# A change to a kernel

A Trainium2 kernel in raw Bass. Each change is traced through the code before it is run; then its result is given, and at the end why.

## The inputs

From the reference program:

~~~python
D_MODEL = 1024
BATCH = 1
SEQ = 512
DEPTH = 1
CHUNK = 64
Q_BLOCK = 128
FOX_HEADS = 8
FOX_HEAD_DIM = 64
FOX_WIDTH = FOX_HEADS * FOX_HEAD_DIM
DIFF_HEADS = 4
DIFF_HALF_DIM = 64
DIFF_HEAD_DIM = 2 * DIFF_HALF_DIM
DIFF_WIDTH = DIFF_HEADS * DIFF_HEAD_DIM
MIX_WIDTH = FOX_WIDTH + DIFF_WIDTH
IN_COLS = 3 * FOX_WIDTH + FOX_HEADS + 3 * DIFF_WIDTH
PEER_HEADS = 8
PEER_N_KEYS = 128
PEER_N_EXPERTS = PEER_N_KEYS * PEER_N_KEYS
PEER_HALF_DIM = 128
PEER_QUERY_DIM = 2 * PEER_HALF_DIM
PEER_TOPK = 16
PEER_TOKEN_BLOCK = 128
RMS_EPS = 1e-6
kernel_name = "hybrid_fox_diffattn_peer_block"
_drawn_inputs = setup_inputs
def setup_inputs(seed: int = 0) -> dict:
    key = jax.random.key(seed)
    ks = jax.random.split(key, 17)
    f32 = jnp.float32
    n = lambda k, shape, sc: jax.random.normal(k, shape, f32) * sc
    return {
        "x": n(ks[0], (BATCH, SEQ, D_MODEL), 1.0),
        "norm1_g": 1.0 + n(ks[1], (DEPTH, D_MODEL), 0.02),
        "w_in": n(ks[2], (DEPTH, D_MODEL, IN_COLS), D_MODEL ** -0.5),
        "b_f": 2.5 + n(ks[3], (DEPTH, FOX_HEADS), 0.5),
        "lambda_q1": n(ks[4], (DEPTH, DIFF_HALF_DIM), 0.1),
        "lambda_k1": n(ks[5], (DEPTH, DIFF_HALF_DIM), 0.1),
        "lambda_q2": n(ks[6], (DEPTH, DIFF_HALF_DIM), 0.1),
        "lambda_k2": n(ks[7], (DEPTH, DIFF_HALF_DIM), 0.1),
        "subln_g": 1.0 + n(ks[8], (DEPTH, DIFF_HEAD_DIM), 0.02),
        "w_out": n(ks[9], (DEPTH, MIX_WIDTH, D_MODEL), MIX_WIDTH ** -0.5),
        "norm2_g": 1.0 + n(ks[10], (DEPTH, D_MODEL), 0.02),
        "peer_w_q": n(ks[11], (DEPTH, D_MODEL, PEER_HEADS * PEER_QUERY_DIM), D_MODEL ** -0.5),
        "peer_sub_keys": n(ks[12], (DEPTH, PEER_HEADS, 2, PEER_N_KEYS, PEER_HALF_DIM), PEER_HALF_DIM ** -0.5),
        "peer_u": n(ks[13], (DEPTH, PEER_N_EXPERTS, D_MODEL), D_MODEL ** -0.5),
        "peer_v": n(ks[14], (DEPTH, PEER_N_EXPERTS, D_MODEL), 0.5),
        "final_g": 1.0 + n(ks[15], (D_MODEL,), 0.02),
    }
def setup_inputs(seed=0):
    import zlib
    import numpy as np
    out = dict(_drawn_inputs(seed))
    spreads = {}
    factors = {}
    for name, (base, spread) in spreads.items():
        noise = np.random.default_rng([zlib.crc32(name.encode()), seed]).standard_normal(out[name].shape)
        drawn = base * np.exp(spread * noise) if base else spread * noise
        out[name] = __import__('jax').numpy.asarray(drawn.astype(out[name].dtype))
    for name, factor in factors.items():
        out[name] = (out[name] * factor).astype(out[name].dtype)
    return out
~~~

## The kernel

This version passes the check below. Parts that the changes do not touch are left out, as marked.

~~~python
import math
from contextlib import ExitStack
import concourse.bass as bass
from concourse import mybir
F32 = mybir.dt.float32
I32 = mybir.dt.int32
U32 = mybir.dt.uint32
ALU = mybir.AluOpType
ACT = mybir.ActivationFunctionType
AX = mybir.AxisListType.X
P = 128
HALF_BANK = 256
BANK = 512
EPS = 1e-6
BIG = 1e30
HUGE = 3e38
LAMBDA_INIT = 0.8 - 0.6 * math.exp(-0.3 * 0)
GROUPS = [[0], [1, 2, 3]]
HOSTS = 1
SHARE_ATTEND = [1.5, 2.2, 3.3, 4.4]
SHARE_ROWS = (3.6, 3.6)
SHARE_COLS = (1.0, 2.2)
EARLY_HEADS = 1
TURN_LAG, VALUES_LAG = 3, 4
COLS = 4
U_RING = 4
V_RING = 4
W_RING = 2
EARLY_PLACES = 6
EARLY_SLABS = 16
S_RING = 6
ROW_RING = 12
FOX = 512
def weight_slabs(w_in, w_out, peer_w_q, heads):
    def rows(a):
        return a.reshape(-1, P, a.shape[1]).transpose(1, 0, 2).reshape(P, -1)
    starts = [base + c for base in (0, FOX, 2 * FOX, 3 * FOX + heads, 4 * FOX + heads, 5 * FOX + heads)
              for c in range(0, FOX, HALF_BANK)]
    d = w_out.shape[0]
    return ([rows(w_in[:, c:c + HALF_BANK]) for c in starts]
            + [rows(w_out[r:r + BANK, c:c + BANK]) for r in range(0, d, BANK) for c in range(0, d, BANK)]
            + [rows(peer_w_q[:, c:c + HALF_BANK]) for c in range(0, peer_w_q.shape[1], HALF_BANK)]
            + [rows(w_in[:, 3 * FOX:3 * FOX + heads])])
def build(nc, x, x_cols, g1_cols, slabs, f_cols, b_f, lambda_q1, lambda_k1, lambda_q2, lambda_k2, subln_g,
          norm2_g, sub_cols, peer_u, peer_v, peer_uv, final_g, out):
    _, SEQ, D = x.shape
    KC = D // P
    FH = b_f.shape[1]
    HD = lambda_q1.shape[1]
    DH = subln_g.shape[1]
    NDH = D // 2 // DH
    FW = FH * HD
    TILES = SEQ // P
    K1 = P
    PH = sub_cols.shape[1] // (2 * P)
    TOPK = 16
    SLAB = HALF_BANK
    CHUNK = 64
    slopes = [2.0 ** (-8.0 * (i + 1) / NDH) for i in range(NDH)]
    HEADS = TILES * PH
# ... lines 61 to 66 left out
    N_IN, N_OUT = len(in_kinds), (D // BANK) ** 2
    ITEMS = FH + NDH
    MAPS = FH + 2 * NDH
    def maps_of(item):
        return [item] if item < FH else [FH + 2 * (item - FH), FH + 2 * (item - FH) + 1]
    def item_of(m):
        return m if m < FH else FH + (m - FH) // 2
    def items_of(half):
        return range(FH) if half == 0 else range(FH, ITEMS)
    def run_of(g, half):
        return [(t, it) for t in GROUPS[g] for it in items_of(half)]
    def steps_of(g, half):
        return len(run_of(g, half)) + VALUES_LAG
    def at_step(g, half, step):
        run = run_of(g, half)
        return run[step] if 0 <= step < len(run) else None
# ... lines 83 to 85 left out
    item_no = {ti: i for i, ti in enumerate(item_list)}
    map_list = [(t, m) for t, it in item_list for m in maps_of(it)]
    map_no = {tm: i for i, tm in enumerate(map_list)}
    def parts_of(g, s):
        return list(range(len(GROUPS[g]))) if in_rows(g, s) else [0, 1]
    def turned(g, s):
        return len(GROUPS[g]) == 1 and in_kinds[s][0] not in ("va", "vb")
    def in_rows(g, s):
        return in_kinds[s][0] in ("va", "vb") or turned(g, s)
    def projections(g, lo, hi):
        ps = []
        for s in range(lo, hi):
            ps += [("project", g, s, q) for q in parts_of(g, s)]
            if s > 0 and turned(g, s - 1) and s > lo:
                ps += [("turn", g, s - 1)]
        assert not turned(g, hi - 1)
        return ps
# ... lines 103 to 117 left out
    def woven(a, b):
        def placed(ps):
            total, at, out = sum(share(p) for p in ps), 0.0, []
            for p in ps:
                at += share(p)
                out.append((at / total, p))
            return out
        return [p for _, p in sorted(placed(a) + placed(b), key=lambda x: x[0])]
    def normed(g, t):
        return [("norm1", g, t), ("xT", g, t)]
# ... lines 128 to 136 left out
        def over(t, half):
            return len(items_of(half)) * (tiles.index(t) + 1) - 1 + VALUES_LAG
# ... lines 139 to 170 left out
    GRP = TOPK // COLS
    SLOTS = HOSTS * PH * GRP
    GAPS = 2 * COLS + 1
# ... lines 174 to 176 left out
    AFTER = [[] for _ in range(SLOTS * GAPS)]
# ... lines 178 to 184 left out
    ORDER = BEFORE + [p for ps in AFTER for p in ps]
    MM = []
# ... lines 187 to 223 left out
    def mm_done(name):
        return mm_no[name] + 1
    ON_SCALAR = ("project", "turn", "mixT", "hT", "query", "keys")
    with ExitStack() as ctx:
        def sb(name, shape, dt=F32):
            return ctx.enter_context(nc.sbuf_tensor(name, shape, dt))
        def sem(name):
            return ctx.enter_context(nc.semaphore(name))
# ... lines 232 to 246 left out
        xs = sb("xs", [P, D])
        hn = sb("hn", [P, D])
        fin = sb("fin", [P, D])
# ... lines 250 to 253 left out
        pT = map_mem[:, S_RING * SEQ:4 * D].rearrange("p (s n) -> p s n", s=2)
# ... lines 255 to 257 left out
        gfb = sb("gfb", [P, D])
# ... lines 259 to 261 left out
        ident = sb("ident", [P, P])
        diag = sb("diag", [P, COLS, P])
# ... lines 264 to 271 left out
        eps = sb("eps", [P, 1])
# ... lines 273 to 276 left out
        stat = sb("stat", [P, 16])
# ... lines 278 to 300 left out
        fin_inv = sb("fin_inv", [P, 1])
        gsum = sb("gsum", [P, 1])
        gate = sb("gate", [P, 2, TOPK])
        hid = sb("hid", [P, 2, TOPK])
        gel = sb("gel", [P, 2, TOPK])
        coef = sb("coef", [P, 2, TOPK])
# ... lines 307 to 317 left out
        EARLY_ROWS, FREED_ROWS = 4, 8
        assert len(row_mem) == ROW_RING
        def bank(name):
            return ctx.enter_context(nc.psum_tensor(name, [P, BANK], F32))
        acc = [bank("acc0"), bank("acc1")]
        mm = [bank("mm0"), bank("mm1"), acc[0]]
        sc_b = [bank("sc0"), bank("sc1"), acc[1]]
        tr_b = bank("tr")
# ... lines 326 to 350 left out
        tr_full, tr_drained = sem("tr_full"), sem("tr_drained")
        pv_done = sem("pv_done")
# ... lines 353 to 357 left out
        row_in = [sem(f"row_in{i}") for i in range(ROW_RING)]
        dot_done = sem("dot_done")
        gelu_done = sem("gelu_done")
        coef_done = sem("coef_done")
        diag_done = sem("diag_done")
        v_used = sem("v_used")
        acc_drained = sem("acc_drained")
        fin_step = sem("fin_step")
        fin_root = sem("fin_root")
        hn_ready = sem("hn_ready")
        out_done = sem("out_done")
        def emptied(name):
            scalar = name[0] in ON_SCALAR
            count = sum((u[0] in ON_SCALAR) == scalar for u in MM[:mm_no[name] + 1])
            return (mm_copied if scalar else mm_drained), count
        def slab_place(n):
            if n < EARLY_SLABS:
                return n % EARLY_PLACES, n - EARLY_PLACES
            early = [m for m in range(EARLY_SLABS) if m % EARLY_PLACES == n % W_RING]
            return n % W_RING, n - W_RING if n >= EARLY_SLABS + W_RING else early[-1]
        def slab_count(n):
            return 1 + (slab_count(slab_place(n)[1]) if slab_place(n)[1] >= 0 else 0)
        def slab_view(n, sl):
            w = slab_mem[slab_place(n)[0]]
            if N_IN <= sl < N_IN + N_OUT:
                return w.rearrange("p (c n) -> p c n", n=BANK)
            return w.rearrange("p (c n) -> p c n", c=KC)
        HOSTED = HOSTS * PH * TOPK
        def row_place(n, c):
            i = TOPK * n + c - HOSTED
            return i % ROW_RING, i // ROW_RING + 1
        def u_row(n, c):
            return row_mem[row_place(n, c)[0]][:, 0:D]
        def v_row(n, c):
            return row_mem[row_place(n, c)[0]][:, D:2 * D]
        def pieces_in(n, grp, gap):
            return AFTER[(n * GRP + grp) * GAPS + gap]
        TK = 28
        TK_IDX = 25
        TK_NEG = 26
        PARTS = 9
        FIN = 3
# ... lines 400 to 402 left out
        def _(sp):
            sp.dma_start(g1c[:, :], g1_cols).then_inc(g1_in, 16)
            sp.dma_start(xs[:, :], x_cols).then_inc(xt_in, 16)
            def load_slab(n):
                g, sl = slab_order[n]
                place, before = slab_place(n)
                if before >= 0:
                    sp.wait_ge(mm_full, slab_last_use[slab_order[before]] + 1)
                sp.dma_start(slab_mem[place], slabs[sl]).then_inc(slab_in[place], 16)
            load_slab(0)
            sp.dma_start(h[:, 0, :], x[0, 0:P, :]).then_inc(x_in[0], 16)
            for n in range(1, EARLY_PLACES - 1):
                load_slab(n)
            sp.dma_start(wf[:, :, :].rearrange("p c n -> p (c n)"), f_cols).then_inc(consts_in, 16)
            sp.dma_start(bf[:, :], b_f.rearrange("a p -> p a")).then_inc(consts_in, 16)
            for i, v in enumerate((lambda_q1, lambda_q2, lambda_k1, lambda_k2)):
                sp.dma_start(lam_in[:, i, :], v).then_inc(consts_in, 16)
            sp.dma_start(sub_c[:, :], subln_g.rearrange("a p -> p a")).then_inc(consts_in, 16)
            for n in range(EARLY_PLACES - 1, N_IN):
                load_slab(n)
            sp.dma_start(g2b[:, :], norm2_g.broadcast_to([P, D])).then_inc(gains_in, 16)
            sp.dma_start(subkT[:, :, :].rearrange("p c n -> p (c n)"), sub_cols).then_inc(subk_in, 16)
            for n in range(N_IN, N_IN + N_OUT + 2):
                load_slab(n)
            for t in range(1, TILES):
                sp.dma_start(h[:, t, :], x[0, t * P:(t + 1) * P, :]).then_inc(x_in[t], 16)
            sp.dma_start(gfb[:, :], final_g.rearrange("(a n) -> a n", a=1).broadcast_to([P, D])).then_inc(out_done, 16)
            for n in range(N_IN + N_OUT + 2, len(slab_order)):
                load_slab(n)
            with sp.Fori(0, TILES) as t:
                sp.wait_ge(fin_step, FIN * t + FIN)
                sp.dma_start(out[0, bass.ds(t * P, P), :], fin[:, :]).then_inc(out_done, 16)
            sp.wait_ge(out_done, 16 * (TILES + 1))
        @block.gpsimd
        def _(pool):
            nc.gpsimd.memset(ident[:, :], 0.0).then_inc(pool_const, 1)
            nc.gpsimd.memset(causal[:, :], 0.0).then_inc(pool_const, 1)
            nc.gpsimd.iota(fin[:, 0:SEQ].bitcast(I32), pattern=[[1, SEQ]], base=-(SEQ - P), channel_multiplier=-1).then_inc(pool_const, 1)
            nc.gpsimd.iota(iota_i[:, :], pattern=[[1, TOPK]], base=0, channel_multiplier=0).then_inc(pool_const, 1)
            pool.wait_ge(pool_const, 4)
            nc.gpsimd.affine_select(out=ident[:, :], in_=ident[:, :], compare_op=ALU.not_equal, fill=1.0,
                                    base=0, pattern=[[-1, P]], channel_multiplier=1).then_inc(pool_const, 1)
            nc.gpsimd.affine_select(out=causal[:, SEQ - P:SEQ], in_=causal[:, SEQ - P:SEQ], compare_op=ALU.is_ge, fill=-BIG,
                                    base=0, pattern=[[-1, P]], channel_multiplier=1).then_inc(pool_const, 1)
            def gather_u(n, c):
                if n or c >= U_RING:
                    pool.wait_ge(dot_done, TOPK * n + c + 1 - U_RING)
                nc.gpsimd.indirect_dma_start(
                    out=u_ring[:, c % U_RING, :], out_offset=None, in_=peer_u[0],
                    in_offset=bass.IndirectOffsetOnAxis(ap=eidx[n % 3][:, c:c + 1], axis=0)).then_inc(u_in[c % U_RING], 16)
            def gather_v(n, c):
                if n or c >= V_RING:
                    pool.wait_ge(v_used, TOPK * n + c + 1 - V_RING)
                nc.gpsimd.indirect_dma_start(
                    out=v_ring[:, c % V_RING, :], out_offset=None, in_=peer_v[0],
                    in_offset=bass.IndirectOffsetOnAxis(ap=eidx[n % 3][:, c:c + 1], axis=0)).then_inc(v_in[c % V_RING], 16)
            def gather_row(n, c):
                place, lap = row_place(n, c)
                if lap > 1:
                    pool.wait_ge(v_used, TOPK * n + c + 1 - ROW_RING)
                elif place == EARLY_ROWS:
                    pool.wait_ge(dot_done, HOSTED)
                    pool.wait_ge(v_used, HOSTED)
                elif place == FREED_ROWS:
                    pool.wait_ge(mm_full, len(MM))
                nc.gpsimd.indirect_dma_start(
                    out=row_mem[place], out_offset=None, in_=peer_uv,
                    in_offset=bass.IndirectOffsetOnAxis(ap=eidx[n % 3][:, c:c + 1], axis=0)).then_inc(row_in[place], 16)
            def numbers_of(n):
                pool.wait_ge(topk_step, TK * n + TK_IDX)
            numbers_of(0)
            for c in range(COLS):
                gather_u(0, c)
            for n in range(PH * HOSTS):
                for c in range(TOPK):
                    ahead = TOPK * n + c + COLS
                    if ahead < HOSTED:
                        if ahead % TOPK == 0:
                            numbers_of(n + 1)
                        gather_u(ahead // TOPK, ahead % TOPK)
                    gather_v(n, c)
            for n in range(PH * HOSTS, HEADS):
                numbers_of(n)
                for c in range(TOPK):
                    gather_row(n, c)
        @block.tensor
        def _(pe):
            def mm_bank(name):
                n = mm_no[name]
                if n >= len(mm):
                    pe.wait_ge(*emptied(MM[n - len(mm)]))
                return mm[n % len(mm)]
            def transposes(name, src):
                b = mm_bank(name)
                for j in range(4):
                    last = nc.tensor.transpose(b[:, j * P:(j + 1) * P], src(j), ident[:, :])
                last.then_inc(mm_full, 1)
            def slab(g, sl):
                n = slab_order.index((g, sl))
                pe.wait_ge(slab_in[slab_place(n)[0]], 16 * slab_count(n))
                return slab_view(n, sl)
            def rows_out(name, j, w):
                bk = mm_bank(name)
                for c in range(KC):
                    if name[1:3] == (0, 0) and c % 4 == 0:
                        pe.wait_ge(xt_ready, c // 4 + 1)
                    last = nc.tensor.matmul(bk[:, 0:SLAB], actT[:, c, j * P:(j + 1) * P], w[:, c, :],
                                            start=(c == 0), stop=(c == KC - 1))
                last.then_inc(mm_full, 1)
            def cols_out(name, n, w, q):
                bk = mm_bank(name)
                for c in range(KC):
                    last = nc.tensor.matmul(bk[:, 0:n], w[:, c, q * P:(q + 1) * P], actT[:, c, 0:n],
                                            start=(c == 0), stop=(c == KC - 1))
                last.then_inc(mm_full, 1)
            def turn(name, at):
                bk = mm_bank(name)
                for q in range(2):
                    last = nc.tensor.transpose(bk[:, q * P:(q + 1) * P], staged[:, at, q * P:(q + 1) * P], ident[:, :])
                last.then_inc(mm_full, 1)
# ... lines 523 to 602 left out
            def attend(g, half, step):
                if step == 0:
                    pe.wait_ge(*emptied(("project", g, N_IN // 2 * (half + 1) - 1, len(GROUPS[g]) - 1)))
                if half == 0:
                    scores(g, half, step)
                    turned_map(g, half, step)
                else:
                    turned_map(g, half, step)
                    scores(g, half, step)
                values(g, half, step)
# ... lines 613 to 632 left out
            def turned_map(g, half, step):
                if at_step(g, half, step - TURN_LAG):
                    t, it = at_step(g, half, step - TURN_LAG)
                    k = item_no[(t, it)]
                    if it < FH:
                        pe.wait_ge(exp_done, map_no[(t, it)] + 1)
                    else:
                        pe.wait_ge(comb_done, NDH * t + it - FH + 1)
                    if k >= 1:
                        pe.wait_ge(tr_drained, k)
                    slot = map_no[(t, maps_of(it)[0])] % S_RING
                    for q in range(t + 1):
                        last = nc.tensor.transpose(tr_b[:, q * P:(q + 1) * P], s_maps[:, slot, q * P:(q + 1) * P], ident[:, :])
                    last.then_inc(tr_full, 1)
            def values(g, half, step):
                if at_step(g, half, step - VALUES_LAG):
                    t, it = at_step(g, half, step - VALUES_LAG)
                    k = item_no[(t, it)]
                    pe.wait_ge(tr_drained, k + 1)
                    if it == items_of(half)[0] and half_no[(t, half)] > 0:
                        pe.wait_ge(o_drained, half_no[(t, half)])
                    w = HD if it < FH else DH
                    col = HD * it if it < FH else DH * (it - FH)
                    vcol = col if it < FH else FW + col
                    for q in range(t + 1):
                        last = nc.tensor.matmul(o_b[:, col:col + w], pT[:, k % 2, q * P:(q + 1) * P], v_all[:, q, vcol:vcol + w],
                                                start=(q == 0), stop=(q == t))
                    last.then_inc(pv_done, 1)
            def peer_group(n, g0):
                for c in range(g0, g0 + COLS):
                    if n % PH == 0 and c == 0:
                        pe.wait_ge(acc_drained, 2 * (n // PH))
                    place, lap = row_place(n, c)
                    pe.wait_ge(row_in[place], 16 * lap)
                    pe.wait_ge(diag_done, TOPK * n + c + 1 - HOSTED)
                    for half in range(2):
                        last = nc.tensor.matmul(acc[half][:, :], diag[:, c % COLS, :], v_row(n, c)[:, half * BANK:(half + 1) * BANK],
                                                start=(n % PH == 0 and c == 0), stop=(n % PH == PH - 1 and c == TOPK - 1))
                    last.then_inc(v_used, 1)
            pe.wait_ge(pool_const, 6)
            for p_ in BEFORE:
                piece(*p_)
            for tile in range(HOSTS):
                for n in range(PH * tile, PH * tile + PH):
                    for grp in range(GRP):
                        for gap in range(GAPS):
                            for p_ in pieces_in(n, grp, gap):
# ... lines 680 to 684 left out
        def _(act):
            asked = [0]
            given = [0]
            def mm_wait(name):
                act.wait_ge(mm_full, mm_done(name))
                return mm[mm_no[name] % len(mm)]
            def four(b):
                return b[:, :].rearrange("p (c n) -> p c n", c=4)
            def root(dst, src, scale, count=None):
                asked[0] += 1
                given[0] += 1
                act.wait_ge(norm_ask, asked[0])
                nc.scalar.activation(dst, src, ACT.Sqrt, scale=scale, bias=eps[:, 0:1]).then_inc(act_norm, 1)
            def norm_rows(kind, t, st):
                if xs_prev.get((kind, t)) is not None:
                    act.wait_ge(mm_full, mm_done(xs_prev[(kind, t)]))
                if xs_no.get((kind, t), 0) > 1:
                    act.wait_ge(xs_ready, xs_no[(kind, t)] - 1)
                nc.scalar.activation(xs[:, :] if t or kind != "norm1" else hn[:, :], h[:, t, :], ACT.Square,
                                     accum_out=stat[:, st:st + 1]).then_inc(squared, 1)
                act.wait_ge(squared, squares[(kind, t)])
                nc.scalar.activation(stat[:, st + 1:st + 2], stat[:, st:st + 1], ACT.Sqrt, scale=1.0 / D,
                                     bias=eps[:, 0:1]).then_inc(act_norm, 1)
                given[0] += 1
            def query_scale(knd, ch):
                return HD ** -0.5 if knd == "qa" else -(HD ** -0.5) / slopes[ch - KC // 2]
            def piece(kind, *p):
# ... lines 712 to 765 left out
                elif kind == "query":
# ... lines 767 to 769 left out
                    if len(GROUPS[g]) > 1:
                        nc.scalar.activation(qyT[:, c2 % 3, 0:n], bk[:, 0:n], ACT.Copy).then_inc(mm_copied, 1)
                    elif c2 % 2 == 0:
                        nc.scalar.activation(staged[:, c2 // 2 % 2, :], bk[:, 0:SLAB], ACT.Copy).then_inc(mm_copied, 1)
                    else:
                        for q in range(2):
                            last = nc.scalar.activation(qyT[:, (c2 - 1 + q) % 3, 0:n], bk[:, q * P:(q + 1) * P], ACT.Copy)
                        last.then_inc(mm_copied, 1)
                elif kind == "keys":
                    g, hd = p
                    for t in GROUPS[g]:
                        bk = mm_wait(("keys", hd, t))
                        nc.scalar.activation(key_sc[:, PH * t + hd, :], bk[:, 0:2 * K1], ACT.Copy).then_inc(mm_copied, 1)
                elif kind == "lambda":
                    asked[0] += 1
                    given[0] += 1
                    act.wait_ge(norm_ask, asked[0])
                    nc.scalar.activation(lam_s[0:1, 2:4], lam_s[0:1, 0:2], ACT.Exp).then_inc(act_norm, 1)
                elif kind == "forget":
                    n = P * len(GROUPS[p[0]])
                    asked[0] += 1
                    act.wait_ge(norm_ask, asked[0])
                    nc.scalar.activation(e_f[:, 0:n], e_f[:, 0:n], ACT.Exp, scale=-1.0).then_inc(act_norm, 1)
                    given[0] += 2
                    act.wait_ge(act_norm, given[0] - 1)
                    nc.scalar.activation(e_f[:, 0:n], e_f[:, 0:n], ACT.Ln, bias=1.0).then_inc(act_norm, 1)
                elif kind == "attend":
                    g, half, step = p
                    if at_step(g, half, step - TURN_LAG):
                        t, it = at_step(g, half, step - TURN_LAG)
                        k, nk = item_no[(t, it)], P * (t + 1)
                        act.wait_ge(tr_full, k + 1)
                        if k >= 2:
                            act.wait_ge(pv_done, k - 1)
                        nc.scalar.activation(pT[:, k % 2, 0:nk], tr_b[:, 0:nk], ACT.Copy).then_inc(tr_drained, 1)
                    if at_step(g, half, step):
                        t, it = at_step(g, half, step)
                        for m in maps_of(it):
                            k = map_no[(t, m)]
                            act.wait_ge(sc_drained, k + 1)
                            s = s_maps[:, k % S_RING, 0:P * (t + 1)]
                            nc.scalar.activation(s, s, ACT.Exp, scale=-1.0, bias=negmax[t % 2][:, m:m + 1],
                                                 accum_out=rowsum[t % 2][:, m:m + 1]).then_inc(exp_done, 1)
            def gate_exp(n):
                act.wait_ge(topk_step, TK * n + TK_NEG)
                nc.scalar.activation(gexp[:, :], top_v[:, :], ACT.Exp, bias=gneg[:, 0:1], accum_out=gsum[:, 0:1]).then_inc(gexp_done, 1)
            def gelu(n, par, g0):
                act.wait_ge(dot_done, TOPK * n + g0 + COLS)
                nc.scalar.activation(gel[:, par, g0:g0 + COLS], hid[:, par, g0:g0 + COLS], ACT.Gelu).then_inc(gelu_done, 1)
            def peer_group(n, par, g0):
                gelu(n, par, g0)
                act.wait_ge(coef_done, GRP * n + g0 // COLS + 1)
                for c in range(COLS):
                    act.wait_ge(v_used, TOPK * n + g0 + c + 1 - COLS)
                    nc.scalar.activation(diag[:, c, :], ident[:, :], ACT.Copy,
                                         scale=coef[:, par, g0 + c:g0 + c + 1]).then_inc(diag_done, 1)
            def fin_rt(t):
                act.wait_ge(fin_step, FIN * t + 1)
                nc.scalar.activation(stat[:, 7:8], stat[:, 6:7], ACT.Sqrt, scale=1.0 / D, bias=eps[:, 0:1]).then_inc(fin_root, 1)
            act.wait_ge(eps_ready, 1)
            nc.scalar.activation(fin_inv[:, :], eps[:, :], ACT.Sqrt)
            act.wait_ge(pool_const, 6)
            for p_ in BEFORE:
                piece(*p_)
            gate_exp(0)
            for tile in range(HOSTS):
# ... lines 836 to 839 left out
                                gelu(n, n % 2, grp * COLS)
                            for p_ in pieces_in(n, grp, gap):
                                piece(*p_)
                        if tile and n == PH * tile and grp == 0:
                            fin_rt(tile - 1)
                        if grp == 2:
                            gate_exp(n + 1)
            for n in range(PH * HOSTS, HEADS):
                for grp in range(GRP):
                    peer_group(n, n % 2, grp * COLS)
                    if n % PH == 0 and grp == 0:
                        fin_rt(n // PH - 1)
                    if grp == 2 and n + 1 < HEADS:
                        gate_exp(n + 1)
            fin_rt(TILES - 1)
        @block.vector
        def _(dve):
            chain = [0]
            rooted = [0]
            handed = [0]
            def link(ins):
                chain[0] += 1
                ins.then_inc(dve_chain, 1)
                dve.wait_ge(dve_chain, chain[0])
            def from_act(ins, steps=1):
                ins.then_inc(norm_ask, 1)
                rooted[0] += steps
                dve.wait_ge(act_norm, rooted[0])
            def mm_wait(name):
                dve.wait_ge(mm_full, mm_done(name))
                return mm[mm_no[name] % len(mm)]
            def four(b):
                return b[:, :].rearrange("p (c n) -> p c n", c=4)
            def half_of(odd):
                return ident[0:FH, 0:FH].rearrange("p (a b) -> p a b", b=2)[:, :, odd]
            def norm_root():
                rooted[0] += 1
                dve.wait_ge(act_norm, rooted[0])
# ... lines 878 to 1012 left out
            def after_topk(n, k):
                dve.wait_ge(topk_step, TK * n + k)
            def topk_first(n, par):
                dve.wait_ge(*emptied(("keys", n % PH, n // PH)))
                def after(k):
                    after_topk(n, k)
                s1 = [key_sc[:, n, 0:K1], key_sc[:, n, K1:2 * K1]]
                for q in range(2):
                    nc.vector.max(tk_v[:, q, 0:8], s1[q]).then_inc(topk_step, 1)
                for q in range(2):
                    after(q + 1)
                    nc.vector.match_replace(tk_w[:, q, :], tk_v[:, q, 0:8], s1[q], -HUGE).then_inc(topk_step, 1)
                for q in range(2):
                    nc.vector.max_index(tk_i[:, q, 0:8], tk_v[:, q, 0:8], s1[q]).then_inc(topk_step, 1)
                for q in range(2):
                    after(q + 3)
                    nc.vector.max(tk_v[:, q, 8:16], tk_w[:, q, :]).then_inc(topk_step, 1)
                for q in range(2):
                    after(q + 7)
                    nc.vector.max_index(tk_i[:, q, 8:16], tk_v[:, q, 8:16], tk_w[:, q, :]).then_inc(topk_step, 1)
                nc.vector.tensor_tensor(out=cand[:, :, :], in0=tk_v[:, 0, :].unsqueeze(2).broadcast_to([P, TOPK, TOPK]),
                                        in1=tk_v[:, 1, :].unsqueeze(1).broadcast_to([P, TOPK, TOPK]),
                                        op=ALU.add).then_inc(topk_step, 1)
                after(10)
                nc.vector.tensor_copy(tk_if[:, :, :], tk_i[:, :, :]).then_inc(topk_step, 1)
            def topk_second(n, par, part):
                def after(k):
                    after_topk(n, k)
# ... lines 1041 to 1073 left out
                else:
                    after(23)
                    nc.vector.tensor_reduce(picked[:, :, :].rearrange("p a b -> p (a b)"), onehot[:, :, :], AX, ALU.add).then_inc(topk_step, 1)
                    after(24)
                    if n >= 3:
                        dve.wait_ge(v_used, TOPK * (n - 2))
                    nc.vector.scalar_tensor_tensor(out=eidx[n % 3][:, :], in0=picked[:, 0, :], scalar=float(K1), in1=picked[:, 1, :],
                                                   op0=ALU.mult, op1=ALU.add).then_inc(topk_step, 1)
                    nc.vector.tensor_scalar(gneg[:, :], top_v[:, 0:1], -1.0, None, ALU.mult).then_inc(topk_step, 1)
            def topk_gates(n, par):
                def after(k):
                    after_topk(n, k)
                dve.wait_ge(gexp_done, n + 1)
                nc.vector.reciprocal(gsum[:, :], gsum[:, :]).then_inc(topk_step, 1)
                after(27)
                nc.vector.tensor_scalar(gate[:, par, :], gexp[:, :], gsum[:, 0:1], None, ALU.mult).then_inc(topk_step, 1)
                after(28)
            def dot(n, par, c):
                dve.wait_ge(u_in[c % U_RING], 16 * (TOPK // U_RING) * n + 16 * (c // U_RING + 1))
                nc.vector.tensor_tensor_reduce(out=u_ring[:, c % U_RING, :], in0=u_ring[:, c % U_RING, :], in1=hn[:, :],
                                               scale=1.0, scalar=0.0, op0=ALU.mult, op1=ALU.add,
                                               accum_out=hid[:, par, c:c + 1]).then_inc(dot_done, 1)
            def row_dots(n, par, g0):
                for c in range(g0, g0 + COLS):
                    place, lap = row_place(n, c)
                    dve.wait_ge(row_in[place], 16 * lap)
                    nc.vector.tensor_tensor_reduce(out=u_row(n, c), in0=u_row(n, c), in1=hn[:, :],
                                                   scale=1.0, scalar=0.0, op0=ALU.mult, op1=ALU.add,
                                                   accum_out=hid[:, par, c:c + 1]).then_inc(dot_done, 1)
            def coefs(n, par, g0):
                dve.wait_ge(gelu_done, GRP * n + g0 // COLS + 1)
                nc.vector.tensor_tensor(out=coef[:, par, g0:g0 + COLS], in0=gel[:, par, g0:g0 + COLS],
                                        in1=gate[:, par, g0:g0 + COLS], op=ALU.mult).then_inc(coef_done, 1)
            def add_row(n, par, c):
                dve.wait_ge(v_in[c % V_RING], 16 * (TOPK // V_RING) * n + 16 * (c // V_RING + 1))
                dve.wait_ge(coef_done, GRP * n + c // COLS + 1)
                if n or c:
                    dve.wait_ge(v_used, TOPK * n + c)
                ht = h[:, n // PH, :]
                nc.vector.scalar_tensor_tensor(out=ht, in0=v_ring[:, c % V_RING, :], scalar=coef[:, par, c:c + 1], in1=ht,
                                               op0=ALU.mult, op1=ALU.add).then_inc(v_used, 1)
            def hn_tile(t):
                ht = h[:, t, :] if isinstance(t, int) else h[:, bass.ds(t, 1), :].rearrange("p a n -> p (a n)")
                rt = rstd2[:, t:t + 1] if isinstance(t, int) else rstd2[:, bass.ds(t, 1)]
                nc.vector.scalar_tensor_tensor(out=hn[:, :], in0=ht, scalar=rt, in1=g2b[:, :], op0=ALU.mult, op1=ALU.mult).then_inc(hn_ready, 1)
                dve.wait_ge(hn_ready, t + 1)
            def fin_tile(t):
                dve.wait_ge(v_used, PH * TOPK * (t + 1))
                dve.nop(nofuse=True)
                dve.wait_ge(out_done, 16 * (t + 1))
                dve.nop(nofuse=True)
                for half in range(2):
                    cols = slice(half * BANK, (half + 1) * BANK)
                    ht = h[:, t, cols] if isinstance(t, int) else h[:, bass.ds(t, 1), cols].rearrange("p a n -> p (a n)")
                    nc.vector.tensor_tensor(out=fin[:, cols], in0=acc[half][:, :], in1=ht, op=ALU.add).then_inc(acc_drained, 1)
                dve.wait_ge(acc_drained, 2 * t + 2)
                nc.vector.tensor_tensor_reduce(out=xs[:, :], in0=fin[:, :], in1=fin[:, :], scale=1.0, scalar=0.0,
                                               op0=ALU.mult, op1=ALU.add, accum_out=stat[:, 6:7]).then_inc(fin_step, 1)
                dve.wait_ge(fin_root, t + 1)
                nc.vector.reciprocal(fin_inv[:, :], stat[:, 7:8]).then_inc(fin_step, 1)
                dve.wait_ge(fin_step, FIN * t + 2)
                nc.vector.scalar_tensor_tensor(out=fin[:, :], in0=fin[:, :], scalar=fin_inv[:, 0:1], in1=gfb[:, :],
                                               op0=ALU.mult, op1=ALU.mult).then_inc(fin_step, 1)
            nc.vector.memset(ones[:, :], 1.0)
            nc.vector.memset(ones_row[:, :], 1.0)
            nc.vector.memset(eps[:, :], EPS).then_inc(eps_ready, 1)
            nc.vector.memset(selq[:, :, :, :], 0.0)
            link(nc.vector.memset(caug[:, :], 0.0))
# ... lines 1142 to 1159 left out
            def topk_all(n, par):
                topk_first(n, par)
                for part in range(PARTS):
                    topk_second(n, par, part)
                topk_gates(n, par)
            def next_head(n, par, grp):
                if grp == 0:
                    topk_first(n + 1, 1 - par)
                elif grp == 1:
                    for part in range(PARTS):
                        topk_second(n + 1, 1 - par, part)
                elif grp == 3:
                    topk_gates(n + 1, 1 - par)
# ... lines 1173 to 1201 left out
                dve.wait_ge(*emptied(MM[-1]))
                dve.wait_ge(*emptied(next(u for u in reversed(MM) if u[0] not in ON_SCALAR)))
                for half in range(2):
                    link(nc.vector.memset(acc[half][:, :], 0.0))
            for n in range(PH * HOSTS, HEADS):
                t, par = n // PH, n % 2
                if n % PH == 0:
                    hn_tile(t)
                for grp in range(GRP):
                    row_dots(n, par, grp * COLS)
                    coefs(n, par, grp * COLS)
                    if n % PH == 0 and grp == 0:
                        fin_tile(t - 1)
                    if grp == 0 and n + 1 < HEADS:
                        if n == PH * HOSTS:
                            topk_first(n + 1, 1 - par)
                        for part in range(PARTS):
                            topk_second(n + 1, 1 - par, part)
                    elif grp == 3:
                        if n + 1 < HEADS:
                            topk_gates(n + 1, 1 - par)
                        if n + 2 < HEADS:
                            topk_first(n + 2, par)
            fin_tile(TILES - 1)
_TABLES = ('peer_u', 'peer_v')
_INS = ['x', 'x_cols', 'g1_cols', 'slabs', 'f_cols', 'b_f', 'lambda_q1', 'lambda_k1', 'lambda_q2', 'lambda_k2', 'subln_g',
        'norm2_g', 'sub_cols', 'peer_u', 'peer_v', 'peer_uv', 'final_g']
def kernel(**inputs):
    import numpy as _np
    import concourse.bacc as _bacc
    from concourse import mybir as _mybir
    from concourse.bass_utils import run_bass_kernel_spmd as _run
    nc = _bacc.Bacc("TRN2", target_bir_lowering=False, num_devices=1)
# ... lines 1235 to 1243 left out
    for name in _INS:
        a = _np.ascontiguousarray(given[name])
        arrays[f"in_{name}_dram"] = a
        args.append(nc.dram_tensor(f"in_{name}_dram", a.shape, _mybir.dt.from_np(a.dtype), kind="ExternalInput").ap())
    shape = inputs['x'].shape
    args.append(nc.dram_tensor("out_0_dram", shape, _mybir.dt.from_np(_np.dtype('float32')), kind="ExternalOutput").ap())
# ... lines 1250 to 1253 left out
~~~

## The check

Each version is built for the chip and then run in the instruction-level simulator with its race detector on. The run must end, and the outputs must be finite and agree with the reference within bounds. A version can fail by a data race, a semaphore race, a deadlock, NaN or inf, wrong values, a read of memory that it has not written, or a refusal by the build. The simulator fills memory that was never written with NaN and refuses most reads of bytes that still belong to an earlier tile.

## Change 1, to the kernel above

~~~diff
--- before.py
+++ after.py
@@ -364,6 +364,9 @@
         acc_drained = sem("acc_drained")
         fin_step = sem("fin_step")
         fin_root = sem("fin_root")
+        last_made = sem("last_made")
+        last_squared = sem("last_squared")
+        last_scaled = sem("last_scaled")
         hn_ready = sem("hn_ready")
         out_done = sem("out_done")
         def emptied(name):
@@ -429,10 +432,14 @@
             sp.dma_start(gfb[:, :], final_g.rearrange("(a n) -> a n", a=1).broadcast_to([P, D])).then_inc(out_done, 16)
             for n in range(N_IN + N_OUT + 2, len(slab_order)):
                 load_slab(n)
-            with sp.Fori(0, TILES) as t:
+            for t in range(TILES - 1):
                 sp.wait_ge(fin_step, FIN * t + FIN)
-                sp.dma_start(out[0, bass.ds(t * P, P), :], fin[:, :]).then_inc(out_done, 16)
-            sp.wait_ge(out_done, 16 * (TILES + 1))
+                sp.dma_start(out[0, t * P:(t + 1) * P, :], fin[:, :]).then_inc(out_done, 16)
+            sp.wait_ge(fin_step, FIN * TILES)
+            sp.dma_start(out[0, SEQ - P:SEQ, BANK:D], fin[:, BANK:D]).then_inc(out_done, 16)
+            sp.wait_ge(last_scaled, 1)
+            sp.dma_start(out[0, SEQ - P:SEQ, 0:BANK], fin[:, 0:BANK]).then_inc(out_done, 16)
+            sp.wait_ge(out_done, 16 * (TILES + 2))
         @block.gpsimd
         def _(pool):
             nc.gpsimd.memset(ident[:, :], 0.0).then_inc(pool_const, 1)
@@ -660,14 +667,20 @@
                     last.then_inc(pv_done, 1)
             def peer_group(n, g0):
                 for c in range(g0, g0 + COLS):
-                    if n % PH == 0 and c == 0:
+                    first = n % PH == 0 and c == 0
+                    if first:
                         pe.wait_ge(acc_drained, 2 * (n // PH))
+                    if first and n // PH == TILES - 1:
+                        first = False
+                        for half in range(2):
+                            nc.tensor.matmul(acc[half][:, :], ident[:, :], h[:, TILES - 1, half * BANK:(half + 1) * BANK],
+                                             start=True, stop=False)
                     place, lap = row_place(n, c)
                     pe.wait_ge(row_in[place], 16 * lap)
                     pe.wait_ge(diag_done, TOPK * n + c + 1 - HOSTED)
                     for half in range(2):
                         last = nc.tensor.matmul(acc[half][:, :], diag[:, c % COLS, :], v_row(n, c)[:, half * BANK:(half + 1) * BANK],
-                                                start=(n % PH == 0 and c == 0), stop=(n % PH == PH - 1 and c == TOPK - 1))
+                                                start=first, stop=(n % PH == PH - 1 and c == TOPK - 1))
                     last.then_inc(v_used, 1)
             pe.wait_ge(pool_const, 6)
             for p_ in BEFORE:
@@ -795,13 +808,6 @@
                     nc.scalar.activation(e_f[:, 0:n], e_f[:, 0:n], ACT.Ln, bias=1.0).then_inc(act_norm, 1)
                 elif kind == "attend":
                     g, half, step = p
-                    if at_step(g, half, step - TURN_LAG):
-                        t, it = at_step(g, half, step - TURN_LAG)
-                        k, nk = item_no[(t, it)], P * (t + 1)
-                        act.wait_ge(tr_full, k + 1)
-                        if k >= 2:
-                            act.wait_ge(pv_done, k - 1)
-                        nc.scalar.activation(pT[:, k % 2, 0:nk], tr_b[:, 0:nk], ACT.Copy).then_inc(tr_drained, 1)
                     if at_step(g, half, step):
                         t, it = at_step(g, half, step)
                         for m in maps_of(it):
@@ -810,6 +816,13 @@
                             s = s_maps[:, k % S_RING, 0:P * (t + 1)]
                             nc.scalar.activation(s, s, ACT.Exp, scale=-1.0, bias=negmax[t % 2][:, m:m + 1],
                                                  accum_out=rowsum[t % 2][:, m:m + 1]).then_inc(exp_done, 1)
+                    if at_step(g, half, step - TURN_LAG):
+                        t, it = at_step(g, half, step - TURN_LAG)
+                        k, nk = item_no[(t, it)], P * (t + 1)
+                        act.wait_ge(tr_full, k + 1)
+                        if k >= 2:
+                            act.wait_ge(pv_done, k - 1)
+                        nc.scalar.activation(pT[:, k % 2, 0:nk], tr_b[:, 0:nk], ACT.Copy).then_inc(tr_drained, 1)
             def gate_exp(n):
                 act.wait_ge(topk_step, TK * n + TK_NEG)
                 nc.scalar.activation(gexp[:, :], top_v[:, :], ACT.Exp, bias=gneg[:, 0:1], accum_out=gsum[:, 0:1]).then_inc(gexp_done, 1)
@@ -823,6 +836,23 @@
                     act.wait_ge(v_used, TOPK * n + g0 + c + 1 - COLS)
                     nc.scalar.activation(diag[:, c, :], ident[:, :], ACT.Copy,
                                          scale=coef[:, par, g0 + c:g0 + c + 1]).then_inc(diag_done, 1)
+            def peer_last(n, par, g0):
+                for c in range(g0, g0 + COLS):
+                    act.wait_ge(dot_done, TOPK * n + c + 1)
+                    nc.scalar.activation(gel[:, par, c:c + 1], hid[:, par, c:c + 1], ACT.Gelu).then_inc(gelu_done, 1)
+                    act.wait_ge(coef_done, GRP * n + c - g0 + GRP)
+                    act.wait_ge(v_used, TOPK * n + c + 1 - COLS)
+                    nc.scalar.activation(diag[:, c - g0, :], ident[:, :], ACT.Copy,
+                                         scale=coef[:, par, c:c + 1]).then_inc(diag_done, 1)
+            def fin_last(t):
+                act.wait_ge(v_used, PH * TOPK * TILES)
+                for half in range(2):
+                    nc.scalar.activation(xs[:, half * BANK:(half + 1) * BANK], acc[half][:, :], ACT.Square,
+                                         accum_out=stat[:, 8 + half:9 + half]).then_inc(last_squared, 1)
+                act.wait_ge(fin_step, FIN * t + 1)
+                nc.scalar.activation(stat[:, 7:8], stat[:, 10:11], ACT.Sqrt, scale=1.0 / D, bias=eps[:, 0:1]).then_inc(fin_root, 1)
+                act.wait_ge(fin_step, FIN * t + 2)
+                nc.scalar.activation(fin[:, 0:BANK], fin[:, 0:BANK], ACT.Copy, scale=fin_inv[:, 0:1]).then_inc(last_scaled, 1)
             def fin_rt(t):
                 act.wait_ge(fin_step, FIN * t + 1)
                 nc.scalar.activation(stat[:, 7:8], stat[:, 6:7], ACT.Sqrt, scale=1.0 / D, bias=eps[:, 0:1]).then_inc(fin_root, 1)
@@ -846,12 +876,15 @@
                             gate_exp(n + 1)
             for n in range(PH * HOSTS, HEADS):
                 for grp in range(GRP):
+                    if n == HEADS - 1 and grp == GRP - 1:
+                        peer_last(n, n % 2, grp * COLS)
+                        break
                     peer_group(n, n % 2, grp * COLS)
                     if n % PH == 0 and grp == 0:
                         fin_rt(n // PH - 1)
                     if grp == 2 and n + 1 < HEADS:
                         gate_exp(n + 1)
-            fin_rt(TILES - 1)
+            fin_last(TILES - 1)
         @block.vector
         def _(dve):
             chain = [0]
@@ -1100,6 +1133,16 @@
                     nc.vector.tensor_tensor_reduce(out=u_row(n, c), in0=u_row(n, c), in1=hn[:, :],
                                                    scale=1.0, scalar=0.0, op0=ALU.mult, op1=ALU.add,
                                                    accum_out=hid[:, par, c:c + 1]).then_inc(dot_done, 1)
+            def last_rows(n, par, g0):
+                for c in range(g0, g0 + COLS):
+                    place, lap = row_place(n, c)
+                    dve.wait_ge(row_in[place], 16 * lap)
+                    nc.vector.tensor_tensor_reduce(out=u_row(n, c), in0=u_row(n, c), in1=hn[:, :],
+                                                   scale=1.0, scalar=0.0, op0=ALU.mult, op1=ALU.add,
+                                                   accum_out=hid[:, par, c:c + 1]).then_inc(dot_done, 1)
+                    dve.wait_ge(gelu_done, GRP * n + c - g0 + GRP)
+                    nc.vector.tensor_tensor(out=coef[:, par, c:c + 1], in0=gel[:, par, c:c + 1],
+                                            in1=gate[:, par, c:c + 1], op=ALU.mult).then_inc(coef_done, 1)
             def coefs(n, par, g0):
                 dve.wait_ge(gelu_done, GRP * n + g0 // COLS + 1)
                 nc.vector.tensor_tensor(out=coef[:, par, g0:g0 + COLS], in0=gel[:, par, g0:g0 + COLS],
@@ -1117,6 +1160,21 @@
                 rt = rstd2[:, t:t + 1] if isinstance(t, int) else rstd2[:, bass.ds(t, 1)]
                 nc.vector.scalar_tensor_tensor(out=hn[:, :], in0=ht, scalar=rt, in1=g2b[:, :], op0=ALU.mult, op1=ALU.mult).then_inc(hn_ready, 1)
                 dve.wait_ge(hn_ready, t + 1)
+            def fin_last(t):
+                dve.wait_ge(v_used, PH * TOPK * TILES)
+                dve.nop(nofuse=True)
+                dve.wait_ge(out_done, 16 * TILES)
+                dve.nop(nofuse=True)
+                for half in (1, 0):
+                    cols = slice(half * BANK, (half + 1) * BANK)
+                    nc.vector.tensor_tensor(out=fin[:, cols], in0=acc[half][:, :], in1=gfb[:, cols], op=ALU.mult).then_inc(last_made, 1)
+                dve.wait_ge(last_squared, 2)
+                nc.vector.tensor_tensor(out=stat[:, 10:11], in0=stat[:, 8:9], in1=stat[:, 9:10], op=ALU.add).then_inc(fin_step, 1)
+                dve.wait_ge(fin_root, t + 1)
+                nc.vector.reciprocal(fin_inv[:, :], stat[:, 7:8]).then_inc(fin_step, 1)
+                dve.wait_ge(fin_step, FIN * t + 2)
+                dve.wait_ge(last_made, 2)
+                nc.vector.tensor_scalar(fin[:, BANK:D], fin[:, BANK:D], fin_inv[:, 0:1], None, ALU.mult).then_inc(fin_step, 1)
             def fin_tile(t):
                 dve.wait_ge(v_used, PH * TOPK * (t + 1))
                 dve.nop(nofuse=True)
@@ -1208,6 +1266,9 @@
                 if n % PH == 0:
                     hn_tile(t)
                 for grp in range(GRP):
+                    if n == HEADS - 1 and grp == GRP - 1:
+                        last_rows(n, par, grp * COLS)
+                        break
                     row_dots(n, par, grp * COLS)
                     coefs(n, par, grp * COLS)
                     if n % PH == 0 and grp == 0:
@@ -1222,7 +1283,7 @@
                             topk_gates(n + 1, 1 - par)
                         if n + 2 < HEADS:
                             topk_first(n + 2, par)
-            fin_tile(TILES - 1)
+            fin_last(TILES - 1)
 _TABLES = ('peer_u', 'peer_v')
 _INS = ['x', 'x_cols', 'g1_cols', 'slabs', 'f_cols', 'b_f', 'lambda_q1', 'lambda_k1', 'lambda_q2', 'lambda_k2', 'subln_g',
         'norm2_g', 'sub_cols', 'peer_u', 'peer_v', 'peer_uv', 'final_g']
~~~

### Trace

**Step 1. The hunks.**
1. New semaphores `last_made`, `last_squared`, `last_scaled`.
2. SP: `Fori` becomes a static loop over tiles 0..2. Tile 3 leaves as two DMAs, `fin[:, 512:1024]` and `fin[:, 0:512]`. The final wait is `out_done >= 16*(TILES+2)`.
3. PE `peer_group`: at n = 24, c = 0, two identity matmuls put `h[:, 3, :]` into `acc[0]`, `acc[1]` with `start=True`; the row matmuls use `start=first`.
4. ACT `attend`, two hunks: the `pT` copy out of `tr_b` moves behind the `Exp` ops; semaphores `tr_full`, `pv_done`, `tr_drained`, `sc_drained`, `exp_done`.
5. ACT `peer_last` (per-column `gel`, `diag`) and `fin_last` (reads `acc`, writes `xs`, `stat[:, 7:10]`, `fin[:, 0:512]`).
6. ACT loop: calls them at n = 31, grp = 3 and at the end.
7. DVE `last_rows` (`hid`, `coef` per column).
8. DVE `fin_last` (reads `acc`, `gfb`, writes `fin`, `stat[:, 10]`, `fin_inv`).
9. DVE loop: calls both.

Constants: TILES = 4, PH = 8, HEADS = 32, GRP = 4, HOSTED = 128, FIN = 3.

**Step 2. SP counts.** `out_done` takes 16 from `gfb`, 48 from tiles 0..2 and 32 from the two halves: 96 = 16·(4+2). DVE `fin_last` waits for 64, which is `gfb` plus three tiles. Could the last halves fill that count? They follow `fin_step >= 12`, which DVE raises only after this wait, so 64 means tile 2's read of `fin` has ended. `fin_step` gains 9 from tiles 0..2 and 3 from `fin_last`, giving 12. The first half is last written by the `tensor_scalar` that raises 12. The second half is last written by the ACT copy that raises `last_scaled`. Each DMA waits on its own writer.

**Step 3. The seed matmuls.** At n = 24, c = 0, `acc_drained >= 6` shows that `fin_tile(2)` has read both banks. Each output is [128, 512] fp32, one bank; operands are SBUF fp32. The Trainium skill, "PSUM — Partial Sum Buffer", names an identity matmul with the first flag as the way to seed an accumulation. `first` is then False, and every later row matmul of tile 3 accumulates on set bits. Is `h[:, 3, :]` finished? Its writers lie in `piece`, left out. On printed lines, `hn_tile(2)` and the memsets after `emptied(MM[-1])` precede `fin_tile(2)` on DVE, and PE has waited on that tile's increments. With HOSTS = 1, `add_row` writes only tile 0. Tiles 1 and 2 keep `start=True` at n = 8 and 16.

**Step 4. The attend reorder.** Can ACT's `Exp` of step s wait on something that needs ACT's copy of step s? Half 0: PE runs scores(s), turned(s), values(s). Values(s−1) for item s−5 needs `tr_drained` from the copy of step s−2; turned(s−1) for item s−4 needs the copy of item s−5, also step s−2. Both precede Exp(s). Half 1: PE runs turned(s) first, for item k = s−3, which needs `tr_drained >= k`, the copy of item k−1 made in ACT step s−1. Then come scores(s), DVE's drain, Exp(s), copy(s). No cycle shows on printed lines. The `s_maps` slot: in half 1 each item takes two of six slots, so step s reuses the slots of item s−3, transposed in turned(s). The drain waits are in `scores` and the DVE `attend`, both left out; Exp(s) still waits on `sc_drained`, and the copy keeps both its waits.

**Step 5. The last group, n = 31, g0 = 12.** Before it, `gelu_done` and `coef_done` stand at 4·31 + 3 = 127. For c = 12: the DVE dot raises `dot_done` to 509; ACT waits 496+13 = 509 and gelu gives 128; DVE waits 124+0+4 = 128 and coef gives 128; ACT waits 128 and `v_used >= 505`, the use of `diag[:, 0]` at c = 8. For c = 15: 512, 131, 131, `v_used >= 508+0`, namely 496+16−4 = 508, one short of c = 12's own count? Row c raises `v_used` to 497+c. Slot 3 was last read at c = 11, which gives 508. The count for c = 12 likewise matches c = 8 at 505. PE waits `diag_done >= 496+c+1−128`, one increment per column as before. The `break` skips `grp == 3` work guarded by `n + 1 < HEADS`, false at 31, so nothing is lost.

**Step 6. Values and small tiles in `fin_last`.** `acc` holds h plus the expert sum; the result is acc·g/√(mean+eps), the same as before. ACT's squares raise `last_squared` to 2 before DVE adds `stat[:, 8:9]` and `stat[:, 9:10]`, giving `fin_step` 10. ACT waits 10, writes the root, `fin_root` 4; the reciprocal gives 11. ACT's scale of `fin[:, 0:512]` waits `fin_step >= 11`. DVE wrote that half earlier, under `last_made`, which ACT does not wait on. This is a lesser doubt. ACT's write of `xs` follows `fin_rt(2)`, which waited `fin_step >= 7`, the DVE write of `xs`. Other users of `stat[:, 8:11]` lie in lines left out.

**Step 7. Two readers of `acc`.** ACT: `act.wait_ge(v_used, PH * TOPK * TILES)`, then `activation(xs..., acc[half][:, :], ACT.Square)` for half 0, then 1. DVE: the same wait for 512, `out_done >= 64`, then `tensor_tensor(out=fin[:, cols], in0=acc[half][:, :], ...)` for half 1, then 0. Does anything order ACT's read of a bank against DVE's read of that bank? `dve.wait_ge(last_squared, 2)` comes after DVE's two reads. ACT's first wait on DVE, `fin_step >= 10`, comes after its two reads. `last_made` is awaited only by DVE itself. Tile 2's output DMA is long done, so both engines are released by one increment, `v_used` = 512. The opposite bank order only staggers them: ACT reads 512 elements at 1.2 GHz, DVE at 0.96 GHz, so ACT can enter `acc1` while DVE is still on it, and `acc0` is equally unguarded. All 128 partitions are read, so every quadrant is shared. The Trainium skill, "PSUM — Partial Sum Buffer", states that two engines on one bank and quadrant collide, a ScalarE read with a VectorE read included, and that such pairs need a semaphore. In the earlier version only DVE read `acc` at this point. No line separates the pair on either bank.

**Step 8. Weighing.** Counts, seeds and operands hold in steps 2, 3 and 5, and the reorder in step 4 shows no cycle. The lack of order in step 7 exists on every schedule and is reached at the end of the run, ahead of the lesser doubt on `fin[:, 0:512]`, which would be the same class of fault. The forecast is a PSUM bank conflict between ACT's `Square` and DVE's multiply on `acc0` or `acc1`.

Verdict before the run: it fails with a data race (chance of passing: 17 in 100).

### Result

The version failed with a data race.

~~~text
PsumBankConflict: PSUM bank conflict (core 0): DVE READ(acc1) and the earlier Activation READ(acc1) both use PSUM bank 1, partitions 0-31, and nothing orders them: the earlier instruction is Activation instruction #834 and engine DVE is only synchronized with Activation instructions through #832.
Prior Instruction I-7839 : ACT Activation out=[dt.float32@xs_set+512:[[1024, 128], [1, 512]], dt.float32@stat_set+9:[[16, 128], [1, 1]]] in=[dt.float32@acc1_set:[[512, 128], [1, 512]], 0, 1, 0] func=ActivationFunctionType.Square  update:S[last_squared]++1
Current Instruction I-11848 : DVE TensorTensor out=[dt.float32@fin_set+512:[[1024, 128], [1, 512]]] in=[dt.float32@acc1_set:[[512, 128], [1, 512]], dt.float32@gfb_set+512:[[1024, 128], [1, 512]]] op=AluOpType.mult  update:S[last_made]++1
~~~

## Trying a fix

Step 7 found this: Activation #834, the `Square` of `acc1`, lies past #832, the last one DVE is synchronized with, when DVE reads bank 1. Each engine's second read must await the other's first; step 6's doubt about `fin[:, 0:BANK]` gets its own wait on `last_made`.

~~~diff
--- before.py
+++ after.py
@@ -848,4 +848,6 @@
                 act.wait_ge(v_used, PH * TOPK * TILES)
                 for half in range(2):
+                    if half == 1:
+                        act.wait_ge(last_made, 1)
                     nc.scalar.activation(xs[:, half * BANK:(half + 1) * BANK], acc[half][:, :], ACT.Square,
                                          accum_out=stat[:, 8 + half:9 + half]).then_inc(last_squared, 1)
@@ -853,4 +855,5 @@
                 nc.scalar.activation(stat[:, 7:8], stat[:, 10:11], ACT.Sqrt, scale=1.0 / D, bias=eps[:, 0:1]).then_inc(fin_root, 1)
                 act.wait_ge(fin_step, FIN * t + 2)
+                act.wait_ge(last_made, 2)
                 nc.scalar.activation(fin[:, 0:BANK], fin[:, 0:BANK], ACT.Copy, scale=fin_inv[:, 0:1]).then_inc(last_scaled, 1)
             def fin_rt(t):
@@ -1168,4 +1171,6 @@
                 for half in (1, 0):
                     cols = slice(half * BANK, (half + 1) * BANK)
+                    if half == 0:
+                        dve.wait_ge(last_squared, 1)
                     nc.vector.tensor_tensor(out=fin[:, cols], in0=acc[half][:, :], in1=gfb[:, cols], op=ALU.mult).then_inc(last_made, 1)
                 dve.wait_ge(last_squared, 2)
~~~

ACT squares `acc0` while DVE multiplies `acc1`; each then waits for the other's first count before changing banks, so both banks are ordered. Neither first read waits on the other engine, so no cycle arises, and the later uncounted increments follow the counted ones. The wait for `last_made` 2 orders ACT's scaling after DVE's write. The remaining risk is a hidden fault in the final values or in left-out uses of `stat[:, 8:11]`, judged small. Chance of passing: 88 in 100.

The patched version passed the check.

The run confirms that both swaps and the wait for `last_made` 2 pass together; the patched version was not run on a chip. The two swap waits cure the conflict and keep the change, giving up only a free start of each engine's second bank. The third wait also orders the write of `fin[:, 0:BANK]` before ACT's scaling; no run shows that it was needed, nor tests any one wait alone.

## Why change 1 failed

The Trainium skill, "PSUM — Partial Sum Buffer", gives the rule that decides: guard PSUM by bank and quadrant, since two engines there collide even when both only read. Before the change, `fin_tile` on DVE was the only reader at this point, so no second reader had to be ordered; the wait on `v_used` orders PE's writes before its reads.

On a chip, by that page, overlapping reads raise `PSUM_COLLISION` (status 1004) and mostly return wrong data; whether these two overlap in time there is not run.

The trace in hindsight. Step 7 decided it; its remark that `acc0` is equally unguarded matches the wait on `last_squared`, though no run shows that conflict. The counts hold, recounted. Step 3 errs on `h[:, 3, :]`: not every writer is left out, since SP's load `sp.dma_start(h[:, t, :], ...)` is printed. What it says of `hn_tile(2)` is true but bears on another tile; the printed call that reads `h[:, 3, :]` before `fin_tile(2)` is `hn_tile(3)`. The patched version adds a wait for step 6's doubt on `fin[:, 0:BANK]`. Steps 3, 4 and 6 rested partly on left-out lines (writers of `h[:, 3, :]`, drain waits for the `s_maps` slots, other users of `stat[:, 8:11]`); the patched version keeps the seed matmuls, the attend reorder and those columns of `stat`, and it passed, which settles them for the simulator.

To carry over. When two different engines among TensorE, ScalarE and VectorE access the same PSUM bank and quadrant, as after an epilogue is split, check that semaphore waits, directly or through a chain, order the two accesses, even when both only read; opposite bank order alone orders nothing.
